# A change to a kernel

A Trainium2 kernel in Tile for eight cores. Each change is traced through the code before it is run; then its result is given, and at the end why.

## The inputs

From the reference program:

~~~python
D_MODEL = 2048
BATCH = 1
SEQ = 256
DEPTH = 1
N_META = 16
HEAD_DIM = 64
MIX_WIDTH = D_MODEL
RWKV_WIDTH = MIX_WIDTH // 2
SB_WIDTH = MIX_WIDTH - RWKV_WIDTH
RWKV_HEADS = RWKV_WIDTH // HEAD_DIM
SB_HEADS = SB_WIDTH // HEAD_DIM
DECAY_LORA = 64
ICLR_LORA = 64
GATE_LORA = 160
RWKV_COLS = 3 * RWKV_WIDTH + DECAY_LORA + ICLR_LORA + GATE_LORA
SB_COLS = 3 * SB_WIDTH
IN_COLS = RWKV_COLS + SB_COLS
D_FF = ((8 * D_MODEL // 3 + 255) // 256) * 256
CONV_WIDTH = 3
SB_BLOCK = 128
DEEPNORM_ALPHA = (2.0 * DEPTH) ** 0.25
DEEPNORM_BETA = (8.0 * DEPTH) ** -0.25
LN_EPS = 1e-5
GN_EPS = 64e-5
RMS_EPS = 1e-6
kernel_name = "hymba_rwkv7_stickbreak_deepnorm_convffn"
_first_inputs = setup_float32
_narrow_inputs = setup_float32
~~~

The reference program's inputs, by name, type and shape, before any split over the cores:

~~~text
x: bfloat16 [1, 256, 2048]
meta_tokens: bfloat16 [16, 2048]
emb_ln_g: bfloat16 [2048]
emb_ln_b: bfloat16 [2048]
w_in: bfloat16 [1, 2048, 6432]
rwkv_mu: bfloat16 [1, 3360]
rwkv_w0: bfloat16 [1, 1024]
rwkv_w2: bfloat16 [1, 64, 1024]
rwkv_a0: bfloat16 [1, 1024]
rwkv_a2: bfloat16 [1, 64, 1024]
rwkv_g2: bfloat16 [1, 160, 1024]
rwkv_k_k: bfloat16 [1, 1024]
rwkv_k_a: bfloat16 [1, 1024]
rwkv_r_k: bfloat16 [1, 16, 64]
rwkv_gn_g: bfloat16 [1, 1024]
rwkv_gn_b: bfloat16 [1, 1024]
sb_norm_g: bfloat16 [1, 1024]
w_out: bfloat16 [1, 2048, 2048]
ln1_g: bfloat16 [1, 2048]
ln1_b: bfloat16 [1, 2048]
ffn_w_up: bfloat16 [1, 2048, 11264]
ffn_conv_w: bfloat16 [1, 3, 5632]
ffn_conv_b: bfloat16 [1, 5632]
ffn_w_down: bfloat16 [1, 5632, 2048]
ln2_g: bfloat16 [1, 2048]
ln2_b: bfloat16 [1, 2048]
~~~

## The kernel

This version passes the check below.

~~~python
import math
import ml_dtypes
import numpy as np
import concourse.bass as bass
import concourse.tile as tile
from concourse import mybir
AF = mybir.ActivationFunctionType
OP = mybir.AluOpType
BF = mybir.dt.bfloat16
F32 = mybir.dt.float32
GR = [list(range(8))]
T = 272
T0 = 14
N1 = T - T0
ALPHA = 2.0 ** 0.25
LAM = math.exp(-0.5)
CH = [(0, 96), (96, 192), (192, 272)]
D_FF = 5632
FF = 704
def input_shard_spec():
    A = ("core_a", "core_b", "hbm")
    return {
        "rwkv_w0": (None, A), "rwkv_a0": (None, A), "rwkv_k_k": (None, A), "rwkv_k_a": (None, A),
        "rwkv_gn_g": (None, A), "rwkv_gn_b": (None, A), "sb_norm_g": (None, A),
        "rwkv_w2": (None, None, A), "rwkv_a2": (None, None, A), "rwkv_g2": (None, None, A),
        "rwkv_r_k": (None, A, None), "w_out": (None, None, A),
        "ffn_conv_w": (None, None, A), "ffn_conv_b": (None, A), "ffn_w_down": (None, A, None),
    }
class _Consts:
    def __init__(self):
        self.cols, self.off, self.n = [], {}, 0
    def add(self, name, a):
        b = np.zeros((128, a.shape[1]), np.float32)
        b[: a.shape[0]] = a
        self.off[name] = (self.n, a.shape[1])
        self.cols.append(b)
        self.n += a.shape[1]
    def table(self):
        return np.concatenate(self.cols, axis=1)
def _consts():
    i = np.arange(128)
    c = _Consts()
    blk = (i[:, None] // 64 == i[None, :] // 64).astype(np.float32)
    c.add("blk", blk)
    c.add("cen", np.eye(128) - blk / 64)
    c.add("blk64", blk / 64)
    c.add("ntri", -(i[:, None] >= i[None, :]).astype(np.float32))
    c.add("nones", -np.ones((128, 128)))
    s = np.arange(96)
    su = (s[:, None] < s[None, :]).astype(np.float32)
    iu = (s[:, None] <= s[None, :]).astype(np.float32)
    c.add("m4", np.concatenate([-su, iu, su, iu], axis=1))
    off = lambda m: ((s[:, None] // (2 * m) == s[None, :] // (2 * m)) & (s[:, None] // m % 2 == 1) & (s[None, :] // m % 2 == 0)).astype(np.float32)
    c.add("nm1", -off(1))
    c.add("m1t", off(1).T)
    for m in (2, 4, 8, 16, 32, 64):
        c.add("lv%d" % m, off(m) + np.eye(96))
    sel = np.zeros((128, 64))
    for p in range(128):
        for t in range(2):
            sel[p, t * 32 + 2 * (p % 16) + t] = 1
    c.add("sel", sel)
    f = _Consts()
    f.add("avg8", (i[:, None] // 8 == i[None, :] // 8) / 8.0)
    f.add("avg4", (i[:, None] % 32 == i[None, :] % 32) / 4.0)
    f.add("ones", np.ones((128, 128)))
    return c, f
def kernel(tc, ins, outs):
    _kernel(tc, ins, outs)
def _kernel(tc, ins, outs, dbg=None):
    nc = tc.nc
    V, S, G, P = nc.vector, nc.scalar, nc.gpsimd, nc.tensor
    out = outs[0]
    cb, cf = _consts()
    tab = nc.inline_tensor(cb.table().astype(ml_dtypes.bfloat16), name="ctab")
    tabf = nc.inline_tensor(cf.table().astype(np.float32), name="ftab")
    with tc.sbuf_pool(name="sb", bufs=1) as pool, tc.psum_pool(name="ps", bufs=1) as pp:
        def sb(name, shape, dt=BF, tag=None, bufs=None):
            if tag is None:
                return pool.tile(shape, dt, name=name)
            return pool.tile(shape, dt, name=name, tag=tag, bufs=bufs)
        def ps(shape=(128, 512), dt=F32, tag="ps", bufs=4):
            return pp.tile(list(shape), dt, name=tag, tag=tag, bufs=bufs)
        def dump(name, ap):
            if dbg is not None and name in dbg:
                nc.sync.dma_start(out=dbg[name][:], in_=ap)
        pid = nc.sync.partition_id()
        pidv = nc.vector.partition_id()
        pidg = nc.gpsimd.partition_id()
        X01 = sb("X01", [128, 2, 2048], tag="xf", bufs=1)
        x0, x1 = X01[:, 0, :], X01[:, 1, :]
        nc.sync.dma_start(out=x0, in_=ins["x"][0, 0:128, :])
        nc.sync.dma_start(out=x1, in_=ins["x"][0, 128:256, :])
        xm = sb("xm", [128, 256])
        nc.scalar.dma_start(out=xm[:], in_=ins["meta_tokens"][:, :].rearrange("t (c f) -> (t c) f", f=256))
        CF = sb("cf", [128, cf.n], F32)
        nc.scalar.dma_start(out=CF[:], in_=tabf[:, :])
        S.preload_act_table_set("natural_log_exp_and_others")
        w_in = ins["w_in"][0]
        wl = sb("wl", [128, 16, 288], tag="wl", bufs=1)
        nc.sync.dma_start(out=wl[:], in_=w_in[:, 3072:3360].rearrange("(k p) n -> p k n", p=128))
        W = {}
        Wall = sb("Wall", [128, 6, 16, 128], tag="big", bufs=1)
        CB = sb("cb", [128, cb.n])
        def loadw(n, o):
            W[n] = Wall[:, len(W)]
            nc.sync.dma_start(out=W[n], in_=w_in[:, bass.ds(pid * 128 + o, 128)].rearrange("(k p) n -> p k n", p=128))
        loadw("k", 1024)
        nc.sync.dma_start(out=CB[:], in_=tab[:, :])
        loadw("r", 0)
        loadw("v", 2048)
        loadw("sq", 3360)
        loadw("sk", 4384)
        loadw("sv", 5408)
        C = lambda n: CB[:, cb.off[n][0]: cb.off[n][0] + cb.off[n][1]]
        Cf = lambda n: CF[:, cf.off[n][0]: cf.off[n][0] + cf.off[n][1]]
        rA, rB, rC = sb("rA", [32, 128]), sb("rB", [32, 128]), sb("rC", [64, 128])
        idt = sb("idt", [128, 128])
        ident = idt[:]
        G.memset(ident, 1.0)
        G.affine_select(ident, ident, [[1, 128]], OP.is_equal, 0.0, base=0, channel_multiplier=-1)
        V.memset(rB[:], 0.0)
        V.memset(rC[:], 0.0)
        eps = sb("eps", [128, 4], F32)
        V.memset(eps[:, 0:1], 1e-5)
        V.memset(eps[:, 1:2], 64e-5)
        V.memset(eps[:, 2:3], 1e-6)
        V.memset(eps[:, 3:4], 8 * math.log(2.0))
        G.dma_start(out=rA[0:16, :], in_=ins["emb_ln_g"][:].rearrange("(k p) -> k p", p=128))
        G.dma_start(out=rA[16:32, :], in_=ins["emb_ln_b"][:].rearrange("(k p) -> k p", p=128))
        mu = ins["rwkv_mu"]
        G.dma_start(out=rB[0:3, :], in_=mu[0, 0:3072].rearrange("(k c) -> k c", c=1024)[:, bass.ds(pidg * 128, 128)])
        G.dma_start(out=rB[3:5, :], in_=mu[0, 3072:3328].rearrange("(k p) -> k p", p=128))
        w2a2 = sb("w2a2", [128, 128])
        G.dma_start(out=w2a2[0:64, :], in_=ins["rwkv_w2"][0])
        G.dma_start(out=w2a2[64:128, :], in_=ins["rwkv_a2"][0])
        for r, n in ((6, "rwkv_w0"), (7, "rwkv_a0"), (8, "rwkv_k_k"), (9, "rwkv_k_a")):
            G.dma_start(out=rB[r:r + 1, :], in_=ins[n][0:1, :])
        G.dma_start(out=rB[5:6, 0:32], in_=mu[0:1, 3328:3360])
        G.dma_start(out=rB[10:11, :], in_=ins["rwkv_r_k"][0:1, :, :].rearrange("a h d -> a (h d)"))
        for r, n in ((11, "rwkv_gn_g"), (12, "rwkv_gn_b"), (13, "sb_norm_g")):
            G.dma_start(out=rB[r:r + 1, :], in_=ins[n][0:1, :])
        g2 = sb("g2", [128, 2, 128])
        G.dma_start(out=g2[:, 0, :], in_=ins["rwkv_g2"][0, 0:128, :])
        G.dma_start(out=g2[0:32, 1, :], in_=ins["rwkv_g2"][0, 128:160, :])
        G.dma_start(out=rC[0:16, :], in_=ins["ln1_g"][0, :].rearrange("(k p) -> k p", p=128))
        G.dma_start(out=rC[16:32, :], in_=ins["ln1_b"][0, :].rearrange("(k p) -> k p", p=128))
        for i in range(3):
            G.dma_start(out=rC[32 + 6 * i: 37 + 6 * i, :], in_=ins["ffn_conv_w"][0, i, 0:640].rearrange("(k p) -> k p", p=128))
            G.dma_start(out=rC[37 + 6 * i: 38 + 6 * i, 0:64], in_=ins["ffn_conv_w"][0, i:i + 1, 640:704])
        G.dma_start(out=rC[50:55, :], in_=ins["ffn_conv_b"][0, 0:640].rearrange("(k p) -> k p", p=128))
        G.dma_start(out=rC[55:56, 0:64], in_=ins["ffn_conv_b"][0:1, 640:704])
        G.dma_start(out=rC[56:58, :], in_=ins["ln1_g"][0, bass.ds(pidg * 256, 256)].rearrange("(k p) -> k p", p=128))
        wo = sb("wo", [128, 16, 256])
        nc.sync.dma_start(out=wo[:], in_=ins["w_out"][0].rearrange("(k p) n -> p k n", p=128))
        wu = sb("wu", [128, 16, 1408])
        w_up = ins["ffn_w_up"][0]
        nc.sync.dma_start(out=wu[:, :, 0:704], in_=w_up[:, bass.ds(pid * FF, FF)].rearrange("(k p) n -> p k n", p=128))
        nc.sync.dma_start(out=wu[:, :, 768:1408], in_=w_up[:, bass.ds(pid * FF + D_FF, 640)].rearrange("(k p) n -> p k n", p=128))
        nc.sync.dma_start(out=wu[:, :, 704:768], in_=w_up[:, bass.ds(pid * FF + D_FF + 640, 64)].rearrange("(k p) n -> p k n", p=128))
        st = sb("st", [128, 9, 6], F32)
        mv = sb("mv", [128, 3, 2], F32)
        rstd = sb("rstd", [128, 3], F32)
        nmr = sb("nmr", [128, 3], F32)
        def rs_nm(i):
            S.activation(rstd[:, i:i + 1], mv[:, i, 1:2], AF.Ln, bias=eps[:, 0:1])
            S.activation(rstd[:, i:i + 1], rstd[:, i:i + 1], AF.Exp, scale=-0.5)
        def nrm(i, ap):
            V.scalar_tensor_tensor(nmr[:, i:i + 1], mv[:, i, 0:1], -1.0, rstd[:, i:i + 1], OP.mult, OP.mult)
            V.tensor_scalar(ap, ap, rstd[:, i:i + 1], nmr[:, i:i + 1], OP.mult, OP.add)
        V.bn_stats(st[:, 8, :], xm[:])
        V.bn_aggr(mv[:, 2, :], st[:, 8:9, :])
        me = sb("me", [128, 2], F32)
        V.tensor_copy(me[:, 0:1], mv[:, 2, 0:1])
        V.scalar_tensor_tensor(me[:, 1:2], mv[:, 2, 0:1], mv[:, 2, 0:1], mv[:, 2, 1:2], OP.mult, OP.add)
        mp = ps(tag="pz", bufs=2)
        P.matmul(mp[:, 0:2], lhsT=Cf("avg8"), rhs=me[:], start=True, stop=True)
        for c in range(4):
            V.bn_stats(st[:, c, :], x0[:, 512 * c:512 * c + 512])
        V.bn_aggr(mv[:, 0, :], st[:, 0:4, :])
        rs_nm(0)
        mm2 = sb("mm2", [128, 1], F32)
        V.tensor_copy(mv[:, 2, 0:1], mp[:, 0:1])
        V.tensor_tensor(mm2[:], mv[:, 2, 0:1], mv[:, 2, 0:1], OP.mult)
        V.tensor_tensor(mv[:, 2, 1:2], mp[:, 1:2], mm2[:], OP.subtract)
        rs_nm(2)
        for c in range(2):
            V.bn_stats(st[:, 4 + c, :], x1[:, 512 * c:512 * c + 512])
        nrm(0, x0)
        for c in range(2, 4):
            V.bn_stats(st[:, 4 + c, :], x1[:, 512 * c:512 * c + 512])
        V.bn_aggr(mv[:, 1, :], st[:, 4:8, :])
        rs_nm(1)
        S.preload_act_table_set("sigmoid_and_others")
        nrm(2, xm[:])
        rp = ps([128, 1024], BF, "pz", 2)
        P.transpose(rp[:, 0:32], rA[:], ident[0:32, 0:32])
        colA = sb("colA", [128, 32], F32)
        V.tensor_copy(colA[:], rp[:, 0:32])
        hT = sb("hT", [128, 16, T], tag="hT", bufs=1)
        pm = ps([128, 1024], BF, "pz", 2)
        for h in range(2):
            P.transpose(pm[:, 128 * h:128 * h + 128], xm[:, 128 * h:128 * h + 128], ident)
        hm = sb("hm", [128, 2, 8, 16], F32)
        gv = colA[:, 0:16].rearrange("p (c h) -> p h c", h=2)
        bv = colA[:, 16:32].rearrange("p (c h) -> p h c", h=2)
        for h in range(2):
            V.tensor_tensor(hm[:, h], pm[:, 128 * h:128 * h + 128].rearrange("p (t c) -> p c t", c=8), gv[:, h, :].unsqueeze(2).broadcast_to([128, 8, 16]), OP.mult)
            G.tensor_tensor(hT[:, h::2, 0:16], hm[:, h], bv[:, h, :].unsqueeze(2).broadcast_to([128, 8, 16]), OP.add)
        nrm(1, x1)
        pts = []
        for k4 in range(4):
            pt = ps([128, 4, 256], BF, "ps", 4)
            for kk in range(4):
                P.transpose(pt[:, kk, 0:128], x0[:, 512 * k4 + 128 * kk:512 * k4 + 128 * kk + 128], ident)
            pts.append(pt)
        for k in range(16):
            pt, kk = pts[k // 4], k % 4
            P.transpose(pt[:, kk, 128:256], x1[:, 128 * k:128 * k + 128], ident)
            if k % 2 == 0:
                V.tensor_scalar(hT[:, k, 16:T], pt[:, kk, :], colA[:, k:k + 1], colA[:, 16 + k:17 + k], OP.mult, OP.add)
            else:
                S.activation(hT[:, k, 16:T], pt[:, kk, :], AF.Identity, bias=colA[:, 16 + k:17 + k], scale=colA[:, k:k + 1])
        dump("hT", hT[:])
        rp2 = ps([128, 1024], BF, "pz", 2)
        P.transpose(rp2[:, 0:32], rB[:], ident[0:32, 0:32])
        colB = sb("colB", [128, 32], F32)
        V.tensor_copy(colB[:], rp2[:, 0:32])
        col = lambda i: colB[:, i - 64:i - 63]
        omm = sb("omm", [128, 8], F32)
        V.tensor_scalar(omm[:, 0:6], colB[:, 0:6], -1.0, 1.0, OP.mult, OP.add)
        V.tensor_scalar(omm[:, 6:7], col(73), -1.0, 1.0, OP.mult, OP.add)
        def projg(a, w, lo, n):
            for k in range(16):
                P.matmul(a[0:n, 0:T], lhsT=w[:, k, lo:lo + n], rhs=hT[:, k, :], start=k == 0, stop=k == 15)
                if k % 4 == 3:
                    yield
        def proj(w, lo, n):
            a = ps()
            for _ in projg(a, w, lo, n):
                pass
            return a
        def mix(a, i, n, name):
            t = sb(name, [128, T], F32, {"l1": "q1", "l2": "q2", "l3": "q3"}.get(name), 1)
            m = colB[0:n, i:i + 1]
            S.activation(t[0:n, :], a[0:n, 0:T], AF.Identity, scale=omm[0:n, i:i + 1])
            V.scalar_tensor_tensor(t[0:n, 1:T], a[0:n, 0:T - 1], m, t[0:n, 1:T], OP.mult, OP.add)
            return t
        yrw = sb("yrw", [128, N1])
        ysb = sb("ysb", [128, N1])
        gg = sb("gg", [128, T])
        colC = sb("colC", [128, 64], F32)
        ST = [(0, 128), (128, 256), (256, 272)]
        def side():
            qT, kT = sb("qT", [128, T]), sb("kT", [128, T])
            a = ps(tag="pz", bufs=2)
            yield from projg(a, W["sq"], 0, 128)
            S.mul(qT[:], a[:, 0:T], 0.125)
            a = ps(tag="pz", bufs=2)
            yield from projg(a, W["sk"], 0, 128)
            S.copy(kT[:], a[:, 0:T])
            vt = sb("vt", [128, 3, 128])
            for i, (s0, s1) in enumerate(ST):
                a = ps(tag="pz", bufs=2)
                for k in range(16):
                    P.matmul(a[0:s1 - s0, 0:128], lhsT=hT[:, k, s0:s1], rhs=W["sv"][:, k, :], start=k == 0, stop=k == 15)
                    if k % 8 == 7:
                        yield
                S.copy(vt[0:s1 - s0, i, :], a[0:s1 - s0, 0:128])
            lg = sb("lg", [128, 2, T])
            for j, (lo, n) in enumerate(((128, 128), (256, 32))):
                a = ps(tag="pz", bufs=2)
                yield from projg(a, wl, lo, n)
                t = mix(a, 4 + j, n, "l%d" % (2 + j))
                G.tensor_scalar(t[0:n], t[0:n], -1.0, 80.0, OP.mult, OP.min)
                S.activation(t[0:n], t[0:n], AF.Exp)
                G.tensor_scalar(t[0:n], t[0:n], 1.0, None, OP.add)
                with nc.allow_low_precision(reason="bf16 matmul operand"):
                    V.reciprocal(lg[0:n, j, :], t[0:n])
                yield
            a = ps(tag="pz", bufs=2)
            P.matmul(a[:, 0:T], lhsT=g2[:, 0, :], rhs=lg[:, 0, :], start=True, stop=False)
            P.matmul(a[:, 0:T], lhsT=g2[0:32, 1, :], rhs=lg[0:32, 1, :], start=False, stop=True)
            S.copy(gg[:], a[:, 0:T])
            a = ps([128, 1024], BF, "pz", 2)
            P.transpose(a[:, 0:64], rC[:], ident[0:64, 0:64])
            S.copy(colC[:], a[:, 0:64])
            yield
            po = ps(tag="po", bufs=1)
            for h in range(2):
                d = slice(64 * h, 64 * h + 64)
                SP = []
                for i, (s0, s1) in enumerate(ST):
                    m, n = s1 - s0, T - s0
                    z = ps(tag="pz", bufs=2)
                    P.matmul(z[0:m, 0:n], lhsT=kT[d, s0:s1], rhs=qT[d, s0:T], start=True, stop=True)
                    e = sb("e%d%d" % (h, i), [128, T], F32, "e", 2)
                    S.activation(e[0:m, 0:n], z[0:m, 0:n], AF.Abs)
                    S.activation(e[0:m, 0:n], e[0:m, 0:n], AF.Exp, scale=-1.0)
                    S.activation(e[0:m, 0:n], e[0:m, 0:n], AF.Ln, bias=1.0)
                    sp = sb("sp%d%d" % (h, i), [128, T])
                    V.scalar_tensor_tensor(sp[0:m, 0:n], z[0:m, 0:n], 0.0, e[0:m, 0:n], OP.max, OP.add)
                    G.affine_select(sp[0:m, 0:m], sp[0:m, 0:m], [[1, m]], OP.is_gt, 0.0, base=0, channel_multiplier=-1)
                    SP.append(sp)
                    yield
                AT = []
                for i, (s0, s1) in enumerate(ST):
                    m, n = s1 - s0, T - s0
                    z = ps(tag="pz", bufs=2)
                    P.matmul(z[0:m, 0:n], lhsT=kT[d, s0:s1], rhs=qT[d, s0:T], start=True, stop=False)
                    P.matmul(z[0:m, 0:n], lhsT=C("ntri")[0:m, 0:m], rhs=SP[i][0:m, 0:n], start=False, stop=i == 2)
                    for j in range(i + 1, 3):
                        j0, j1 = ST[j]
                        P.matmul(z[0:m, j0 - s0:n], lhsT=C("nones")[0:j1 - j0, 0:m], rhs=SP[j][0:j1 - j0, 0:T - j0], start=False, stop=j == 2)
                    at = sb("at%d%d" % (h, i), [128, T], BF, "at", 3)
                    S.activation(at[0:m, 0:n], z[0:m, 0:n], AF.Exp)
                    G.affine_select(at[0:m, 0:m], at[0:m, 0:m], [[1, m]], OP.is_gt, 0.0, base=0, channel_multiplier=-1)
                    AT.append(at)
                    yield
                for i, (s0, s1) in enumerate(ST):
                    m, n = s1 - s0, T - s0
                    P.matmul(po[d, s0:T], lhsT=vt[0:m, i, d], rhs=AT[i][0:m, 0:n], start=i == 0, stop=i == 2)
                yield
            osq = sb("osq", [128, T])
            S.activation(osq[:], po[:, 0:T], AF.Square)
            yield
            pv = ps(tag="pz", bufs=2)
            P.matmul(pv[:, 0:T], lhsT=C("blk64"), rhs=osq[:], start=True, stop=True)
            ors = sb("ors", [128, T], F32)
            S.activation(ors[:], pv[:, 0:T], AF.Ln, bias=eps[:, 2:3])
            S.activation(ors[:], ors[:], AF.Exp, scale=-0.5)
            V.scalar_tensor_tensor(ysb[:], po[:, T0:T], col(77), ors[:, T0:T], OP.mult, OP.mult)
            dump("ysb", ysb[:])
        sg_ = side()
        def pump(n=1):
            for _ in range(n):
                next(sg_, None)
        l1 = mix(proj(wl, 0, 128), 3, 128, "l1")
        la = sb("la", [128, T])
        S.activation(la[0:64, :], l1[0:64, :], AF.Tanh)
        V.tensor_copy(la[64:128, :], l1[64:128, :])
        ak = proj(W["k"], 0, 128)
        px = ps()
        P.matmul(px[:, 0:T], lhsT=w2a2[0:64, :], rhs=la[0:64, :], start=True, stop=True)
        sg = sb("sg", [128, T], F32)
        S.activation(sg[:], px[:, 0:T], AF.Sigmoid, bias=col(70))
        pa = ps()
        P.matmul(pa[:, 0:T], lhsT=w2a2[64:128, :], rhs=la[64:128, :], start=True, stop=True)
        aa = sb("aa", [128, T], F32)
        S.activation(aa[:], pa[:, 0:T], AF.Sigmoid, bias=col(71))
        S.preload_act_table_set("natural_log_exp_and_others")
        km = mix(ak, 1, 128, "km")
        ksq = sb("ksq", [128, T])
        S.activation(ksq[:], km[:], AF.Square, scale=col(72))
        NC = 3
        cs = sb("cs", [128, 290], F32)
        V.memset(cs[:, 0:1], 0.0)
        V.memset(cs[:, T + 1:290], 0.0)
        V.tensor_tensor_scan(cs[:, 1:T + 1], sg[:], sg[:], 0.0, OP.add, OP.bypass)
        mid = sb("mid", [128, 4], F32)
        for c, (a, b) in enumerate(CH):
            V.tensor_copy(mid[:, c:c + 1], cs[:, (a + b) // 2:(a + b) // 2 + 1])
        csm = sb("csm", [128, 2, 288], F32)
        mb = mid[:, 0:3].unsqueeze(2).broadcast_to([128, 3, 96])
        V.tensor_tensor(csm[:, 1, :].rearrange("p (c t) -> p c t", c=3), cs[:, 1:289].rearrange("p (c t) -> p c t", c=3), mb, OP.subtract)
        V.tensor_tensor(csm[:, 0, :].rearrange("p (c t) -> p c t", c=3), cs[:, 0:288].rearrange("p (c t) -> p c t", c=3), mb, OP.subtract)
        ff = sb("ff", [128, 2], F32)
        V.tensor_tensor(ff[:], mid[:, 1:3], mid[:, 0:2], OP.subtract)
        Ew, Ei, Ep = sb("Ew", [128, T], F32, "q5", 1), sb("Ei", [128, T], F32, "q6", 1), sb("Ep", [128, T], F32, "q7", 1)
        S.activation(Ei[:], csm[:, 1, 0:T], AF.Exp, scale=LAM)
        S.activation(Ep[:], csm[:, 0, 0:T], AF.Exp, scale=-LAM)
        S.activation(Ew[:], csm[:, 1, 0:T], AF.Exp, scale=-LAM)
        S.activation(ff[:], ff[:], AF.Exp, scale=-LAM)
        ar = proj(W["r"], 0, 128)
        pk = ps()
        P.matmul(pk[:, 0:T], lhsT=C("blk"), rhs=ksq[:], start=True, stop=True)
        rn = sb("rn", [128, T], F32, "q1", 1)
        V.tensor_scalar(rn[:], pk[:, 0:T], 1e-24, 65536.0, OP.max, OP.mult)
        S.activation(rn[:], rn[:], AF.Ln)
        S.activation(rn[:], rn[:], AF.Exp, scale=-0.5, bias=eps[:, 3:4])
        t1 = sb("t1", [128, T], F32)
        G.tensor_scalar(t1[:], aa[:], col(73), omm[:, 6:7], OP.mult, OP.add)
        kp = sb("kp", [128, T], F32)
        G.tensor_tensor(kp[:], km[:], t1[:], OP.mult)
        rm = mix(ar, 0, 128, "rm")
        kkn = sb("kkn", [128, T], F32)
        KR = sb("KR", [128, 2, T])
        BK = sb("BK", [128, 2, T])
        V.scalar_tensor_tensor(kkn[:], km[:], col(72), rn[:], OP.mult, OP.mult)
        V.tensor_tensor(KR[:, 0, :], kkn[:], Ep[:], OP.mult)
        V.tensor_tensor(aa[:], aa[:], Ei[:], OP.mult)
        V.tensor_tensor(BK[:, 0, :], kkn[:], aa[:], OP.mult)
        V.tensor_tensor(KR[:, 1, :], rm[:], Ew[:], OP.mult)
        V.tensor_tensor(BK[:, 1, :], kp[:], Ei[:], OP.mult)
        av_ = proj(W["v"], 0, 128)
        vm32 = mix(av_, 2, 128, "vm32")
        vm = sb("vm", [128, T])
        G.tensor_copy(vm[:], vm32[:])
        rk = sb("rk", [128, T])
        G.tensor_tensor(rk[:], rm[:], kp[:], OP.mult)
        rkw = sb("rkw", [128, 128])
        G.tensor_scalar(rkw[:], C("blk"), col(74), None, OP.mult)
        m4 = C("m4")
        GA, X, NI, TK = [], [], [], []
        for c, (a, b) in enumerate(CH):
            n = b - a
            ga = sb("ga%d" % c, [96, 2, 4, 96])
            xx = sb("xx%d" % c, [96, 2, 2, 96])
            ni = sb("ni%d" % c, [96, 2, 96])
            for h in range(2):
                d = slice(64 * h, 64 * h + 64)
                pq = ps()
                P.matmul(pq[0:n, 0:2 * n], lhsT=BK[d, 0, a:b], rhs=KR[d, :, a:b], start=True, stop=True)
                P.matmul(pq[0:n, 2 * n:4 * n], lhsT=BK[d, 1, a:b], rhs=KR[d, :, a:b], start=True, stop=True)
                V.tensor_tensor(ga[0:n, h, :, 0:n], pq[0:n, 0:4 * n].rearrange("p (g t) -> p g t", g=4), m4[0:n].rearrange("p (g t) -> p g t", g=4)[:, :, 0:n], OP.mult)
                pc = ps()
                P.matmul(pc[0:n, 0:n], lhsT=KR[d, 0, a:b], rhs=BK[d, 0, a:b], start=True, stop=True)
                V.tensor_tensor(xx[0:n, h, 0, 0:n], pc[0:n, 0:n], C("nm1")[0:n, 0:n], OP.mult)
            idb = ident[0:n, 0:n].unsqueeze(1).broadcast_to([n, 2, n])
            V.tensor_tensor(xx[0:n, :, 1, 0:n], ga[0:n, :, 0, 0:n], C("m1t")[0:n, 0:n].unsqueeze(1).broadcast_to([n, 2, n]), OP.mult)
            for z in range(2):
                G.tensor_tensor(xx[0:n, :, z, 0:n], xx[0:n, :, z, 0:n], idb, OP.add)
            G.tensor_tensor(ni[0:n, :, 0:n], ga[0:n, :, 0, 0:n], idb, OP.add)
            GA.append(ga); X.append(xx); NI.append(ni)
            pump(2)
        for c, (a, b) in enumerate(CH):
            n = b - a
            pt = ps([128, 1024], BF)
            P.transpose(pt[0:n, 0:128], vm[:, a:b], ident)
            P.transpose(pt[0:n, 128:256], BK[:, 0, a:b], ident)
            P.transpose(pt[0:n, 256:384], BK[:, 1, a:b], ident)
            tk = sb("tk%d" % c, [96, 3, 128])
            S.copy(tk[0:n].rearrange("p a b -> p (a b)"), pt[0:n, 0:384])
            TK.append(tk)
        for m in (2, 4, 8, 16, 32, 64):
            PB = []
            for c, (a, b) in enumerate(CH):
                n = b - a
                pq = ps()
                for h in range(2):
                    P.matmul(pq[0:n, h * n:h * n + n], lhsT=NI[c][0:n, h, 0:n], rhs=X[c][0:n, h, 0, 0:n], start=True, stop=True)
                pbt = sb("pb%d_%d" % (m, c), [96, 2, 96], BF, "pb%d" % c, 2)
                V.tensor_tensor(pbt[0:n, :, 0:n], pq[0:n, 0:2 * n].rearrange("p (h t) -> p h t", h=2), C("lv%d" % m)[0:n, 0:n].unsqueeze(1).broadcast_to([n, 2, n]), OP.mult)
                PB.append(pbt)
            pump(2)
            for c, (a, b) in enumerate(CH):
                n = b - a
                pbt = PB[c]
                pr = ps()
                for h in range(2):
                    P.matmul(pr[0:n, h * 2 * n:h * 2 * n + n], lhsT=X[c][0:n, h, 1, 0:n], rhs=pbt[0:n, h, 0:n], start=True, stop=True)
                    P.matmul(pr[0:n, h * 2 * n + n:h * 2 * n + 2 * n], lhsT=pbt[0:n, h, 0:n], rhs=X[c][0:n, h, 1, 0:n], start=True, stop=True)
                xn_ = sb("x%d_%d" % (m, c), [96, 2, 2, 96], BF, "xl%d" % c, 2)
                src = pr[0:n, 0:4 * n].rearrange("p (h z t) -> p h z t", h=2, z=2)
                (S.copy if c != 1 else V.tensor_copy)(xn_[0:n, :, :, 0:n], src)
                X[c] = xn_
            pump(2)
        pb = ps()
        P.matmul(pb[:, 0:T], lhsT=rkw[:], rhs=rk[:], start=True, stop=True)
        bon = sb("bon", [128, T], F32)
        V.tensor_tensor(bon[:], pb[:, 0:T], vm32[:], OP.mult)
        py = ps(tag="py", bufs=1)
        Sst = None
        for c, (a, b) in enumerate(CH):
            n = b - a
            pr = ps()
            for h in range(2):
                d = slice(64 * h, 64 * h + 64)
                P.matmul(pr[0:n, d], lhsT=GA[c][0:n, h, 2, 0:n], rhs=TK[c][0:n, 0, d], start=h == 0, stop=c == 0 and h == 1)
            if c:
                P.matmul(pr[0:n, 0:128], lhsT=KR[:, 0, a:b], rhs=Sst[:], start=False, stop=True)
            rh = sb("rh%d" % c, [96, 128])
            V.tensor_copy(rh[0:n, :], pr[0:n, 0:128])
            pu = ps()
            for h in range(2):
                d = slice(64 * h, 64 * h + 64)
                P.matmul(pu[0:n, d], lhsT=X[c][0:n, h, 1, 0:n], rhs=rh[0:n, d], start=True, stop=True)
            u = sb("u%d" % c, [96, 128])
            V.tensor_scalar(u[0:n, :], pu[0:n, 0:128], -1.0, None, OP.mult)
            for h in range(2):
                d = slice(64 * h, 64 * h + 64)
                P.matmul(py[d, a:b], lhsT=TK[c][0:n, 0, d], rhs=GA[c][0:n, h, 3, 0:n], start=True, stop=False)
                P.matmul(py[d, a:b], lhsT=u[0:n, d], rhs=GA[c][0:n, h, 1, 0:n], start=False, stop=c == 0)
            if c:
                P.matmul(py[:, a:b], lhsT=Sst[:], rhs=KR[:, 1, a:b], start=False, stop=True)
            if c < 2:
                pS = ps()
                P.matmul(pS[:, 0:128], lhsT=TK[c][0:n, 2, :], rhs=TK[c][0:n, 0, :], start=True, stop=False)
                P.matmul(pS[:, 0:128], lhsT=TK[c][0:n, 1, :], rhs=u[0:n, :], start=False, stop=True)
                s2 = sb("S%d" % c, [128, 128])
                if c == 0:
                    V.scalar_tensor_tensor(s2[:], pS[:, 0:128], ff[:, 0:1], C("blk"), OP.mult, OP.mult)
                else:
                    sf = sb("sf", [128, 128], F32)
                    V.scalar_tensor_tensor(sf[:], pS[:, 0:128], ff[:, c:c + 1], C("blk"), OP.mult, OP.mult)
                    V.scalar_tensor_tensor(s2[:], Sst[:], ff[:, c:c + 1], sf[:], OP.mult, OP.add)
                Sst = s2
        pump(100)
        yb = sb("yb", [128, T])
        S.copy(yb[:], py[:, 0:T])
        dump("yb", yb[:])
        pc = ps()
        P.matmul(pc[:, 0:T], lhsT=C("cen"), rhs=yb[:], start=True, stop=True)
        ysq = sb("ysq", [128, T])
        S.activation(ysq[:], pc[:, 0:T], AF.Square)
        pv = ps()
        P.matmul(pv[:, 0:T], lhsT=C("blk64"), rhs=ysq[:], start=True, stop=True)
        grs = sb("grs", [128, T], F32, "q2", 1)
        S.activation(grs[:], pv[:, 0:T], AF.Ln, bias=eps[:, 1:2])
        S.activation(grs[:], grs[:], AF.Exp, scale=-0.5)
        gt = sb("gt", [128, T], F32, "q3", 1)
        V.scalar_tensor_tensor(gt[:], pc[:, 0:T], col(75), grs[:], OP.mult, OP.mult)
        V.scalar_tensor_tensor(gt[:], gt[:], col(76), bon[:], OP.add, OP.add)
        V.tensor_tensor(yrw[:], gt[:, T0:T], gg[:, T0:T], OP.mult)
        dump("yrw", yrw[:])
        ES = sb("ES", [128, 2, 8, N1], tag="es", bufs=1)
        esb, erw = ES[:, 0], ES[:, 1]
        def allgather(dst, src, pat="R p f -> S p R f"):
            with tc.collective(replica_groups=GR, shared_outs=[dst], sems=1) as cc:
                (r,) = cc.sems
                inc = cc.remote_dma_broadcast_einops(dst, src, remote_sem=r, repeat=pat)
                cc.wait_inc(r, inc, acquire=[dst])
        with tc.collective(replica_groups=GR, shared_outs=[esb, erw], sems=2) as cc:
            r1_, r2_ = cc.sems
            i1 = cc.remote_dma_broadcast_einops(esb, ysb[:], remote_sem=r1_, repeat="R p f -> S p R f")
            i2 = cc.remote_dma_broadcast_einops(erw, yrw[:], remote_sem=r2_, repeat="R p f -> S p R f")
            cc.wait_inc(r1_, i1, acquire=[esb])
            cc.wait_inc(r2_, i2, acquire=[erw])
        wd = sb("wd", [128, 6, 2048], tag="big", bufs=1)
        nc.sync.dma_start(out=wd[:, 0:5, :], in_=ins["ffn_w_down"][0, 0:640, :].rearrange("(k p) n -> p k n", p=128))
        nc.sync.dma_start(out=wd[0:64, 5, :], in_=ins["ffn_w_down"][0, 640:704, :])
        bc = {}
        for n in ("ln1_g", "ln1_b", "ln2_g", "ln2_b"):
            bc[n] = sb("bc_" + n, [128, 512])
            for g in range(4):
                nc.sync.dma_start(out=bc[n][32 * g:32 * g + 32, :], in_=ins[n][0:1, 512 * g:512 * g + 512].broadcast_to([32, 512]))
        U = sb("U", [128, 8, 2, N1 + 2], tag="wl", bufs=1)
        V.tensor_copy(U[:, :, :, N1:N1 + 1], colC[:, 0:16].rearrange("p (r m) -> p r m", m=2).unsqueeze(3))
        V.tensor_copy(U[:, :, :, N1 + 1:N1 + 2], colC[:, 16:32].rearrange("p (r m) -> p r m", m=2).unsqueeze(3))
        ub, uq, ug = sb("ub", [128, 2, N1]), sb("uq", [128, 2, N1]), sb("ug", [128, 2, N1])
        hown = sb("hown", [128, 2, N1])
        V.tensor_copy(hown[:], hT[:, bass.ds(pidv * 2, 2), T0:T])
        for m in range(2):
            a = ps()
            for k in list(range(8, 16)) + list(range(8)):
                src = erw[:, k, :] if k < 8 else esb[:, k - 8, :]
                P.matmul(a[:, 0:N1], lhsT=wo[:, k, 128 * m:128 * m + 128], rhs=src, start=k == 8, stop=k == 7)
            V.scalar_tensor_tensor(ub[:, m, :], hown[:, m, :], ALPHA, a[:, 0:N1], OP.mult, OP.add)
            S.activation(uq[:, m, :], ub[:, m, :], AF.Square)
            V.tensor_scalar(ug[:, m, :], ub[:, m, :], colC[:, 56 + m:57 + m], None, OP.mult)
        onesb = sb("onesb", [128, 1])
        V.memset(onesb[:], 1.0)
        strow = sb("strow", [1, 2 * N1], F32)
        for i, t in enumerate((ub, uq)):
            a = ps()
            for m in range(2):
                P.matmul(a[0:1, 0:N1], lhsT=onesb[:], rhs=t[:, m, :], start=m == 0, stop=m == 1)
            S.copy(strow[:, i * N1:(i + 1) * N1], a[0:1, 0:N1])
        S8 = sb("S8", [8, 2 * N1], F32)
        allgather(U[:, :, :, 0:N1], ug[:], "R p m f -> S p R m f")
        allgather(S8[:], strow[:], "R p f -> S (R p) f")
        p1, p2 = ps(), ps()
        P.matmul(p1[:, 0:N1], lhsT=Cf("ones")[0:8, :], rhs=S8[:, 0:N1], start=True, stop=True)
        P.matmul(p2[:, 0:N1], lhsT=Cf("ones")[0:8, :], rhs=S8[:, N1:2 * N1], start=True, stop=True)
        mean, rs1, mr1 = sb("mean", [128, T], F32, "q5", 1)[:, 0:N1], sb("rs1", [128, T], F32, "q6", 1)[:, 0:N1], sb("mr1", [128, T], F32, "q7", 1)[:, 0:N1]
        S.mul(mean[:], p1[:, 0:N1], 1.0 / 2048)
        S.activation(mr1[:], mean[:], AF.Square)
        V.scalar_tensor_tensor(rs1[:], p2[:, 0:N1], 1.0 / 2048, mr1[:], OP.mult, OP.subtract)
        V.tensor_scalar(rs1[:], rs1[:], 0.0, 1e-5, OP.max, OP.add)
        S.activation(rs1[:], rs1[:], AF.Ln)
        S.activation(rs1[:], rs1[:], AF.Exp, scale=-0.5)
        V.tensor_tensor(mr1[:], mean[:], rs1[:], OP.mult)
        uo = sb("uo", [128, 16, 32])
        V.tensor_copy(uo[:], U[:].rearrange("p r m f -> p (r m) f")[:, :, bass.ds(pidv * 32 + 2, 32)])
        ro = sb("ro", [1, 2, 4, 32], F32)
        for g in range(4):
            V.tensor_copy(ro[:, 0, g, :], rs1[0:1, bass.ds(pidv * 32 + 2, 32)])
            V.tensor_copy(ro[:, 1, g, :], mr1[0:1, bass.ds(pidv * 32 + 2, 32)])
        pr = ps()
        for z in range(2):
            P.matmul(pr[:, z:z + 1], lhsT=ro[:, z].rearrange("p g t -> p (g t)"), rhs=Cf("ones")[0:1, 0:1], start=True, stop=True)
        rsc = sb("rsc", [128, 2], F32)
        V.tensor_copy(rsc[:, 0:1], pr[:, 0:1])
        V.tensor_scalar(rsc[:, 1:2], pr[:, 1:2], -ALPHA, None, OP.mult)
        pr = ps()
        for g in range(4):
            for j in range(4):
                P.matmul(pr[32 * g:32 * g + 32, 128 * j:128 * j + 128], lhsT=uo[:, 4 * g + j, :], rhs=ident, start=True, stop=True)
        res = sb("res", [128, 512], F32)
        V.tensor_scalar(res[:], pr[:], rsc[:, 0:1], ALPHA, OP.mult, OP.mult)
        V.scalar_tensor_tensor(res[:], bc["ln1_g"][:], rsc[:, 1:2], res[:], OP.mult, OP.add)
        V.scalar_tensor_tensor(res[:], bc["ln1_b"][:], ALPHA, res[:], OP.mult, OP.add)
        dump("res", res[:])
        wsum = sb("wsum", [128, 6], F32)
        cw = lambda i, t: colC[:, 32 + 6 * i + t: 33 + 6 * i + t]
        V.tensor_tensor(wsum[:], colC[:, 32:38], colC[:, 38:44], OP.add)
        V.tensor_tensor(wsum[:], wsum[:], colC[:, 44:50], OP.add)
        act = sb("act", [128, 6, 256])
        Uk = U[:].rearrange("p r m f -> p (r m) f")
        def up(lo):
            a = ps()
            for k in range(16):
                P.matmul(a[:, 0:N1 + 2], lhsT=wu[:, k, lo:lo + 128], rhs=Uk[:, k, :], start=k == 0, stop=k == 15)
            return a
        for t in (5, 0, 1, 2, 3, 4):
            n = 64 if t == 5 else 128
            pg_ = up(640 if t == 5 else 128 * t)
            pv_ = pg_ if t == 5 else up(768 + 128 * t)
            go, vo = slice(0, n), (slice(64, 128) if t == 5 else slice(0, 128))
            cc_ = sb("cc%d" % t, [128, 4], F32)
            V.tensor_scalar(cc_[0:n, 0:1], pg_[go, N1:N1 + 1], -1.0, None, OP.mult)
            V.scalar_tensor_tensor(cc_[0:n, 1:2], pg_[go, N1 + 1:N1 + 2], wsum[0:n, t:t + 1], colC[0:n, 50 + t:51 + t], OP.mult, OP.add)
            V.tensor_scalar(cc_[0:n, 2:3], pv_[vo, N1:N1 + 1], -1.0, None, OP.mult)
            V.tensor_copy(cc_[0:n, 3:4], pv_[vo, N1 + 1:N1 + 2])
            gt_ = sb("gt%d" % t, [128, N1], F32, "fgt", 2)
            V.tensor_tensor(gt_[0:n], pg_[go, 0:N1], rs1[0:n], OP.mult)
            V.scalar_tensor_tensor(gt_[0:n], mr1[0:n], cc_[0:n, 0:1], gt_[0:n], OP.mult, OP.add)
            sv_ = sb("sv%d" % t, [128, 256], F32, "fsv", 2)
            S.activation(sv_[0:n], gt_[0:n, 0:256], AF.Copy, scale=cw(0, t)[0:n])
            V.scalar_tensor_tensor(sv_[0:n], gt_[0:n, 1:257], cw(1, t)[0:n], sv_[0:n], OP.mult, OP.add)
            V.scalar_tensor_tensor(sv_[0:n], gt_[0:n, 2:258], cw(2, t)[0:n], sv_[0:n], OP.mult, OP.add)
            sl_ = sb("sl%d" % t, [128, 256], F32, "fsl", 2)
            S.activation(sl_[0:n], sv_[0:n], AF.Silu, bias=cc_[0:n, 1:2])
            vt_ = sb("vt%d" % t, [128, 256], F32, "fvt", 2)
            V.tensor_tensor(vt_[0:n], pv_[vo, 2:N1], rs1[0:n, 2:N1], OP.mult)
            V.scalar_tensor_tensor(vt_[0:n], mr1[0:n, 2:N1], cc_[0:n, 2:3], vt_[0:n], OP.mult, OP.add)
            V.scalar_tensor_tensor(act[0:n, t, :], vt_[0:n], cc_[0:n, 3:4], sl_[0:n], OP.add, OP.mult)
        dump("act", act[:])
        av = act[:].rearrange("p k (m t) -> p k t m", t=2)
        wv = wd[:].rearrange("p k (g j c) -> p k j g c", g=4, j=4)
        ss = sb("ss", [128, 512], F32)
        st2 = sb("st2", [128, 4, 6], F32)
        sel = C("sel").rearrange("p (t m) -> p t m", t=2)
        PA = sb("PA", [128, 4, 2, 512], tag="hT", bufs=1)
        RE = sb("RE", [128, 4, 2, 512], tag="es", bufs=1)
        for j in range(4):
            part, recv = PA[:, j], RE[:, j]
            for t in range(2):
                a = ps()
                for i, k in enumerate((5, 0, 1, 2, 3, 4)):
                    n = 64 if k == 5 else 128
                    P.matmul(a[:], lhsT=av[0:n, k, t], rhs=wv[0:n, k, j], start=i == 0, stop=i == 5)
                (V.tensor_copy if t else S.copy)(part[:, t, :], a[:])
            with tc.collective(replica_groups=GR, shared_outs=[recv], sems=1) as cc:
                (r,) = cc.sems
                inc = cc.remote_dma_broadcast_einops(recv, part, remote_sem=r, rearrange="R (S i) t c -> S (R i) t c", sizes={"S": 8, "i": 16})
                cc.wait_inc(r, inc, acquire=[recv])
            rd = ps()
            for g in range(4):
                for t in range(2):
                    P.matmul(rd[32 * g:32 * g + 32, 0:128], lhsT=sel[:, t, :], rhs=recv[:, t, 128 * g:128 * g + 128], start=t == 0, stop=t == 1)
            V.tensor_tensor(ss[:, 128 * j:128 * j + 128], rd[:, 0:128], res[:, 128 * j:128 * j + 128], OP.add)
            V.bn_stats(st2[:, j, :], ss[:, 128 * j:128 * j + 128])
        mv2 = sb("mv2", [128, 2], F32)
        V.bn_aggr(mv2[:], st2[:])
        V.scalar_tensor_tensor(mv2[:, 1:2], mv2[:, 0:1], mv2[:, 0:1], mv2[:, 1:2], OP.mult, OP.add)
        a = ps()
        P.matmul(a[:, 0:2], lhsT=Cf("avg4"), rhs=mv2[:], start=True, stop=True)
        f4 = sb("f4", [128, 4], F32)
        V.tensor_copy(f4[:, 0:2], a[:, 0:2])
        V.scalar_tensor_tensor(f4[:, 2:3], f4[:, 0:1], f4[:, 0:1], f4[:, 1:2], OP.mult, OP.subtract)
        V.tensor_scalar(f4[:, 2:3], f4[:, 2:3], -1.0, 0.0, OP.mult, OP.max)
        S.activation(f4[:, 2:3], f4[:, 2:3], AF.Ln, bias=eps[:, 0:1])
        S.activation(f4[:, 2:3], f4[:, 2:3], AF.Exp, scale=-0.5)
        V.tensor_scalar(ss[:], ss[:], f4[:, 0:1], f4[:, 2:3], OP.subtract, OP.mult)
        V.tensor_tensor(ss[:], ss[:], bc["ln2_g"][:], OP.mult)
        yo = sb("yo", [128, 512])
        V.tensor_tensor(yo[:], ss[:], bc["ln2_b"][:], OP.add)
        fin = sb("fin", [128, 8, 512], tag="xf", bufs=1)
        allgather(fin[:], yo[:])
        ov = out[0].rearrange("(r t) (g c) -> g t r c", r=8, g=4)
        for g in range(4):
            (nc.sync if g % 2 else nc.scalar).dma_start(out=ov[g], in_=fin[32 * g:32 * g + 32, :, :])
~~~

## The check

Each version is built for the chip and then run in the instruction-level simulator with its race detector on. The run must end, and the outputs must be finite and agree with the reference within bounds. A version can fail by a data race, a semaphore race, a deadlock, NaN or inf, wrong values, a read of memory that it has not written, or a refusal by the build. The simulator fills memory that was never written with NaN and refuses most reads of bytes that still belong to an earlier tile. Tile gives a tile its slot at its first write; tiles of one tag take their slots in the order in which the code first writes them, while other ready work may be reordered; a deadlock over slots is found when the kernel is built.

## Change 1, to the kernel above

~~~diff
--- before.py
+++ after.py
@@ -92,7 +92,10 @@
         nc.sync.dma_start(out=x0, in_=ins["x"][0, 0:128, :])
         nc.sync.dma_start(out=x1, in_=ins["x"][0, 128:256, :])
         xm = sb("xm", [128, 256])
+        rA, rB, rC, rD = sb("rA", [32, 128]), sb("rB", [32, 128]), sb("rC", [64, 128]), sb("rD", [32, 128])
         nc.scalar.dma_start(out=xm[:], in_=ins["meta_tokens"][:, :].rearrange("t (c f) -> (t c) f", f=256))
+        nc.scalar.dma_start(out=rA[0:16, :], in_=ins["emb_ln_g"][:].rearrange("(k p) -> k p", p=128))
+        nc.scalar.dma_start(out=rA[16:32, :], in_=ins["emb_ln_b"][:].rearrange("(k p) -> k p", p=128))
         CF = sb("cf", [128, cf.n], F32)
         nc.scalar.dma_start(out=CF[:], in_=tabf[:, :])
         S.preload_act_table_set("natural_log_exp_and_others")
@@ -105,6 +108,29 @@
         def loadw(n, o):
             W[n] = Wall[:, len(W)]
             nc.sync.dma_start(out=W[n], in_=w_in[:, bass.ds(pid * 128 + o, 128)].rearrange("(k p) n -> p k n", p=128))
+        C = lambda n: CB[:, cb.off[n][0]: cb.off[n][0] + cb.off[n][1]]
+        Cf = lambda n: CF[:, cf.off[n][0]: cf.off[n][0] + cf.off[n][1]]
+        idt = sb("idt", [128, 128])
+        ident = idt[:]
+        G.memset(ident, 1.0)
+        G.affine_select(ident, ident, [[1, 128]], OP.is_equal, 0.0, base=0, channel_multiplier=-1)
+        V.memset(rB[:], 0.0)
+        V.memset(rC[:], 0.0)
+        V.memset(rD[:], 0.0)
+        eps = sb("eps", [128, 4], F32)
+        V.memset(eps[:, 0:1], 1e-5)
+        V.memset(eps[:, 1:2], 64e-5)
+        V.memset(eps[:, 2:3], 1e-6)
+        V.memset(eps[:, 3:4], 8 * math.log(2.0))
+        mu = ins["rwkv_mu"]
+        w2a2 = sb("w2a2", [128, 128])
+        G.dma_start(out=rB[0:3, :], in_=mu[0, 0:3072].rearrange("(k c) -> k c", c=1024)[:, bass.ds(pidg * 128, 128)])
+        G.dma_start(out=rB[3:5, :], in_=mu[0, 3072:3328].rearrange("(k p) -> k p", p=128))
+        for r, n in ((5, "rwkv_w0"), (6, "rwkv_a0"), (7, "rwkv_k_k"), (8, "rwkv_k_a")):
+            G.dma_start(out=rB[r:r + 1, :], in_=ins[n][0:1, :])
+        G.dma_start(out=w2a2[0:64, :], in_=ins["rwkv_w2"][0])
+        G.dma_start(out=w2a2[64:128, :], in_=ins["rwkv_a2"][0])
+        G.memset(Wall[0:1, 0, 0, 0:1], 0.0)
         loadw("k", 1024)
         nc.sync.dma_start(out=CB[:], in_=tab[:, :])
         loadw("r", 0)
@@ -112,34 +138,10 @@
         loadw("sq", 3360)
         loadw("sk", 4384)
         loadw("sv", 5408)
-        C = lambda n: CB[:, cb.off[n][0]: cb.off[n][0] + cb.off[n][1]]
-        Cf = lambda n: CF[:, cf.off[n][0]: cf.off[n][0] + cf.off[n][1]]
-        rA, rB, rC = sb("rA", [32, 128]), sb("rB", [32, 128]), sb("rC", [64, 128])
-        idt = sb("idt", [128, 128])
-        ident = idt[:]
-        G.memset(ident, 1.0)
-        G.affine_select(ident, ident, [[1, 128]], OP.is_equal, 0.0, base=0, channel_multiplier=-1)
-        V.memset(rB[:], 0.0)
-        V.memset(rC[:], 0.0)
-        eps = sb("eps", [128, 4], F32)
-        V.memset(eps[:, 0:1], 1e-5)
-        V.memset(eps[:, 1:2], 64e-5)
-        V.memset(eps[:, 2:3], 1e-6)
-        V.memset(eps[:, 3:4], 8 * math.log(2.0))
-        G.dma_start(out=rA[0:16, :], in_=ins["emb_ln_g"][:].rearrange("(k p) -> k p", p=128))
-        G.dma_start(out=rA[16:32, :], in_=ins["emb_ln_b"][:].rearrange("(k p) -> k p", p=128))
-        mu = ins["rwkv_mu"]
-        G.dma_start(out=rB[0:3, :], in_=mu[0, 0:3072].rearrange("(k c) -> k c", c=1024)[:, bass.ds(pidg * 128, 128)])
-        G.dma_start(out=rB[3:5, :], in_=mu[0, 3072:3328].rearrange("(k p) -> k p", p=128))
-        w2a2 = sb("w2a2", [128, 128])
-        G.dma_start(out=w2a2[0:64, :], in_=ins["rwkv_w2"][0])
-        G.dma_start(out=w2a2[64:128, :], in_=ins["rwkv_a2"][0])
-        for r, n in ((6, "rwkv_w0"), (7, "rwkv_a0"), (8, "rwkv_k_k"), (9, "rwkv_k_a")):
-            G.dma_start(out=rB[r:r + 1, :], in_=ins[n][0:1, :])
-        G.dma_start(out=rB[5:6, 0:32], in_=mu[0:1, 3328:3360])
-        G.dma_start(out=rB[10:11, :], in_=ins["rwkv_r_k"][0:1, :, :].rearrange("a h d -> a (h d)"))
-        for r, n in ((11, "rwkv_gn_g"), (12, "rwkv_gn_b"), (13, "sb_norm_g")):
-            G.dma_start(out=rB[r:r + 1, :], in_=ins[n][0:1, :])
+        G.dma_start(out=rD[0:1, :], in_=ins["rwkv_r_k"][0:1, :, :].rearrange("a h d -> a (h d)"))
+        for r, n in ((1, "rwkv_gn_g"), (2, "rwkv_gn_b"), (3, "sb_norm_g")):
+            G.dma_start(out=rD[r:r + 1, :], in_=ins[n][0:1, :])
+        G.dma_start(out=rD[4:5, 0:32], in_=mu[0:1, 3328:3360])
         g2 = sb("g2", [128, 2, 128])
         G.dma_start(out=g2[:, 0, :], in_=ins["rwkv_g2"][0, 0:128, :])
         G.dma_start(out=g2[0:32, 1, :], in_=ins["rwkv_g2"][0, 128:160, :])
@@ -168,6 +170,10 @@
         def nrm(i, ap):
             V.scalar_tensor_tensor(nmr[:, i:i + 1], mv[:, i, 0:1], -1.0, rstd[:, i:i + 1], OP.mult, OP.mult)
             V.tensor_scalar(ap, ap, rstd[:, i:i + 1], nmr[:, i:i + 1], OP.mult, OP.add)
+        for c in range(4):
+            V.bn_stats(st[:, c, :], x0[:, 512 * c:512 * c + 512])
+        V.bn_aggr(mv[:, 0, :], st[:, 0:4, :])
+        rs_nm(0)
         V.bn_stats(st[:, 8, :], xm[:])
         V.bn_aggr(mv[:, 2, :], st[:, 8:9, :])
         me = sb("me", [128, 2], F32)
@@ -175,10 +181,6 @@
         V.scalar_tensor_tensor(me[:, 1:2], mv[:, 2, 0:1], mv[:, 2, 0:1], mv[:, 2, 1:2], OP.mult, OP.add)
         mp = ps(tag="pz", bufs=2)
         P.matmul(mp[:, 0:2], lhsT=Cf("avg8"), rhs=me[:], start=True, stop=True)
-        for c in range(4):
-            V.bn_stats(st[:, c, :], x0[:, 512 * c:512 * c + 512])
-        V.bn_aggr(mv[:, 0, :], st[:, 0:4, :])
-        rs_nm(0)
         mm2 = sb("mm2", [128, 1], F32)
         V.tensor_copy(mv[:, 2, 0:1], mp[:, 0:1])
         V.tensor_tensor(mm2[:], mv[:, 2, 0:1], mv[:, 2, 0:1], OP.mult)
@@ -226,10 +228,9 @@
         P.transpose(rp2[:, 0:32], rB[:], ident[0:32, 0:32])
         colB = sb("colB", [128, 32], F32)
         V.tensor_copy(colB[:], rp2[:, 0:32])
-        col = lambda i: colB[:, i - 64:i - 63]
         omm = sb("omm", [128, 8], F32)
-        V.tensor_scalar(omm[:, 0:6], colB[:, 0:6], -1.0, 1.0, OP.mult, OP.add)
-        V.tensor_scalar(omm[:, 6:7], col(73), -1.0, 1.0, OP.mult, OP.add)
+        V.tensor_scalar(omm[:, 0:5], colB[:, 0:5], -1.0, 1.0, OP.mult, OP.add)
+        V.tensor_scalar(omm[:, 6:7], colB[:, 8:9], -1.0, 1.0, OP.mult, OP.add)
         def projg(a, w, lo, n):
             for k in range(16):
                 P.matmul(a[0:n, 0:T], lhsT=w[:, k, lo:lo + n], rhs=hT[:, k, :], start=k == 0, stop=k == 15)
@@ -240,9 +241,10 @@
             for _ in projg(a, w, lo, n):
                 pass
             return a
+        colD = sb("colD", [128, 32], F32)
         def mix(a, i, n, name):
             t = sb(name, [128, T], F32, {"l1": "q1", "l2": "q2", "l3": "q3"}.get(name), 1)
-            m = colB[0:n, i:i + 1]
+            m = colB[0:n, i:i + 1] if i < 5 else colD[0:n, 4:5]
             S.activation(t[0:n, :], a[0:n, 0:T], AF.Identity, scale=omm[0:n, i:i + 1])
             V.scalar_tensor_tensor(t[0:n, 1:T], a[0:n, 0:T - 1], m, t[0:n, 1:T], OP.mult, OP.add)
             return t
@@ -252,6 +254,10 @@
         colC = sb("colC", [128, 64], F32)
         ST = [(0, 128), (128, 256), (256, 272)]
         def side():
+            a = ps([128, 1024], BF, "pz", 2)
+            P.transpose(a[:, 0:32], rD[:], ident[0:32, 0:32])
+            V.tensor_copy(colD[:], a[:, 0:32])
+            V.tensor_scalar(omm[:, 5:6], colD[:, 4:5], -1.0, 1.0, OP.mult, OP.add)
             qT, kT = sb("qT", [128, T]), sb("kT", [128, T])
             a = ps(tag="pz", bufs=2)
             yield from projg(a, W["sq"], 0, 128)
@@ -329,7 +335,7 @@
             ors = sb("ors", [128, T], F32)
             S.activation(ors[:], pv[:, 0:T], AF.Ln, bias=eps[:, 2:3])
             S.activation(ors[:], ors[:], AF.Exp, scale=-0.5)
-            V.scalar_tensor_tensor(ysb[:], po[:, T0:T], col(77), ors[:, T0:T], OP.mult, OP.mult)
+            V.scalar_tensor_tensor(ysb[:], po[:, T0:T], colD[:, 3:4], ors[:, T0:T], OP.mult, OP.mult)
             dump("ysb", ysb[:])
         sg_ = side()
         def pump(n=1):
@@ -343,15 +349,15 @@
         px = ps()
         P.matmul(px[:, 0:T], lhsT=w2a2[0:64, :], rhs=la[0:64, :], start=True, stop=True)
         sg = sb("sg", [128, T], F32)
-        S.activation(sg[:], px[:, 0:T], AF.Sigmoid, bias=col(70))
+        S.activation(sg[:], px[:, 0:T], AF.Sigmoid, bias=colB[:, 5:6])
         pa = ps()
         P.matmul(pa[:, 0:T], lhsT=w2a2[64:128, :], rhs=la[64:128, :], start=True, stop=True)
         aa = sb("aa", [128, T], F32)
-        S.activation(aa[:], pa[:, 0:T], AF.Sigmoid, bias=col(71))
+        S.activation(aa[:], pa[:, 0:T], AF.Sigmoid, bias=colB[:, 6:7])
         S.preload_act_table_set("natural_log_exp_and_others")
         km = mix(ak, 1, 128, "km")
         ksq = sb("ksq", [128, T])
-        S.activation(ksq[:], km[:], AF.Square, scale=col(72))
+        S.activation(ksq[:], km[:], AF.Square, scale=colB[:, 7:8])
         NC = 3
         cs = sb("cs", [128, 290], F32)
         V.memset(cs[:, 0:1], 0.0)
@@ -379,14 +385,14 @@
         S.activation(rn[:], rn[:], AF.Ln)
         S.activation(rn[:], rn[:], AF.Exp, scale=-0.5, bias=eps[:, 3:4])
         t1 = sb("t1", [128, T], F32)
-        G.tensor_scalar(t1[:], aa[:], col(73), omm[:, 6:7], OP.mult, OP.add)
+        G.tensor_scalar(t1[:], aa[:], colB[:, 8:9], omm[:, 6:7], OP.mult, OP.add)
         kp = sb("kp", [128, T], F32)
         G.tensor_tensor(kp[:], km[:], t1[:], OP.mult)
         rm = mix(ar, 0, 128, "rm")
         kkn = sb("kkn", [128, T], F32)
         KR = sb("KR", [128, 2, T])
         BK = sb("BK", [128, 2, T])
-        V.scalar_tensor_tensor(kkn[:], km[:], col(72), rn[:], OP.mult, OP.mult)
+        V.scalar_tensor_tensor(kkn[:], km[:], colB[:, 7:8], rn[:], OP.mult, OP.mult)
         V.tensor_tensor(KR[:, 0, :], kkn[:], Ep[:], OP.mult)
         V.tensor_tensor(aa[:], aa[:], Ei[:], OP.mult)
         V.tensor_tensor(BK[:, 0, :], kkn[:], aa[:], OP.mult)
@@ -399,7 +405,7 @@
         rk = sb("rk", [128, T])
         G.tensor_tensor(rk[:], rm[:], kp[:], OP.mult)
         rkw = sb("rkw", [128, 128])
-        G.tensor_scalar(rkw[:], C("blk"), col(74), None, OP.mult)
+        G.tensor_scalar(rkw[:], C("blk"), colD[:, 0:1], None, OP.mult)
         m4 = C("m4")
         GA, X, NI, TK = [], [], [], []
         for c, (a, b) in enumerate(CH):
@@ -509,8 +515,8 @@
         S.activation(grs[:], pv[:, 0:T], AF.Ln, bias=eps[:, 1:2])
         S.activation(grs[:], grs[:], AF.Exp, scale=-0.5)
         gt = sb("gt", [128, T], F32, "q3", 1)
-        V.scalar_tensor_tensor(gt[:], pc[:, 0:T], col(75), grs[:], OP.mult, OP.mult)
-        V.scalar_tensor_tensor(gt[:], gt[:], col(76), bon[:], OP.add, OP.add)
+        V.scalar_tensor_tensor(gt[:], pc[:, 0:T], colD[:, 1:2], grs[:], OP.mult, OP.mult)
+        V.scalar_tensor_tensor(gt[:], gt[:], colD[:, 2:3], bon[:], OP.add, OP.add)
         V.tensor_tensor(yrw[:], gt[:, T0:T], gg[:, T0:T], OP.mult)
         dump("yrw", yrw[:])
         ES = sb("ES", [128, 2, 8, N1], tag="es", bufs=1)
~~~

### Trace

1. The hunks, in the diff's order.
 - Input hunk: `rA, rB, rC, rD` are allocated early, with `rD` new at [32, 128] bf16. The two `rA` loads move to the scalar queue.
 - Setup hunk: `C`, `Cf`, `ident`, the memsets, `eps`, the `rB` loads and `w2a2` move above `loadw("k", 1024)`. `rB` rows 5 to 8 now hold w0, a0, k_k, k_a. `G.memset(Wall[0:1, 0, 0, 0:1], 0.0)` is added.
 - Removed block: the old copies go. `rD` rows 0 to 4 receive r_k, gn_g, gn_b, sb_norm_g and the 32-wide mu tail.
 - Statistics hunks: the four `bn_stats` of `x0`, its `bn_aggr` and `rs_nm(0)` move ahead of the `xm` statistics.
 - Column hunks: `col` goes; `omm[:, 0:5]` and `omm[:, 6:7]` come from `colB`. `colD` [128, 32] F32 is allocated, and `mix` takes `colD[0:n, 4:5]` for i = 5.
 - `side()` hunk: a "pz" tile takes the transpose of `rD`; `colD` and `omm[:, 5:6]` are written there.
 - Use hunks: each `col(n)` becomes a `colB` or `colD` column.

2. Column renumbering. The old `col(i)` was `colB[:, i - 64:i - 63]`, so 70 was row 6 (w0), 71 row 7 (a0), 72 row 8 (k_k), 73 row 9 (k_a). The new rows are 5, 6, 7, 8, and the uses read `colB[:, 5:6]`, `6:7`, `7:8`, `8:9` in the same roles. Old 74 to 77 were r_k, gn_g, gn_b, sb_norm_g; the new uses are `colD` columns 0, 1, 2, 3, which match `rD` rows 0 to 3. The mu tail sits in row 4 and `mix` reads column 4. The numbering agrees throughout.

3. Rows of `rB` and `rD` that no DMA fills. `V.memset(rB[:], 0.0)` and `V.memset(rD[:], 0.0)` precede the DMA writes in the code, so the transposes `rp2` and `a[:, 0:32]` read only written bytes. `rA` needs no memset, since rows 0:16 and 16:32 are both loaded.

4. Does the added `G.memset` into `Wall` damage the k weights? It writes one bf16 at partition 0, slot 0, and `loadw("k", 1024)` then writes all of `Wall[:, 0]`. In `loadw`, `W[n] = Wall[:, len(W)]` evaluates its right side first, so the first call uses index 0. Both touch the same bytes, and Tile tracks the write after write and generates the wait. The DMA follows the memset, and the final bytes are the weights.

5. Are the moved names defined before use? `pidg` is set near the top; `C` and `Cf` close over `CB` and `CF`, which are assigned just above. `mu` is defined before its first use and is still visible for the later row 4 load of `rD`. `eps` is filled before `rs_nm(0)`. Nothing is missing.

6. Statistics order. `st[:, 0:4, :]` and `mv[:, 0, :]` serve x0; `st[:, 8, :]` and `mv[:, 2, :]` serve xm. The columns are disjoint and `rs_nm(0)` still follows its `bn_aggr`, so the swap changes no value.

7. The "pz" tag. Before `side()` its tiles are mp, rp, pm, rp2, all consumed by copies or tensor ops that come earlier in the code. The new tile in `side()` is read by `V.tensor_copy(colD[:], a[:, 0:32])` straight after its transpose, so its slot can be released for the later ones. With two slots no circular wait appears. The bf16 output has 32 contiguous elements starting at the tile's start, an even count at an aligned address, which is the form in which the Trainium skill's PSUM page says transposed elements land at their own addresses.

8. When does the body of `side()` run? It contains `yield`, so `sg_ = side()` only creates the generator. The transpose of `rD`, the copy into `colD` and the write of `omm[:, 5:6]` are traced at the first `next(sg_, None)`, which only `pump` makes. The first `pump` must therefore be found.

9. Walking the main code after `sg_ = side()`: `l1 = mix(proj(wl, 0, 128), 3, ...)`, `la`, `ak`, `px`, `sg`, `pa`, `aa`, `km`, `ksq`, `cs`, `csm`, the exponentials, `ar`, `pk`, `rn`, `t1`, `kp`, `rm`, `KR`, `BK`, `av_`, `vm`, `rk`, `rkw`. `proj` iterates `projg` and discards its yields; it does not call `pump`. No `pump` stands in this stretch. The first one is `pump(2)` at the end of trip c = 0 of `for c, (a, b) in enumerate(CH)`, which follows `GA.append(ga); X.append(xx); NI.append(ni)`.

10. Which `colD` readers come before that? The `mix` calls here use i = 3, 1, 0, 2, all below 5, so they take `colB`. But `G.tensor_scalar(rkw[:], C("blk"), colD[:, 0:1], None, OP.mult)` stands before the loop. At that point `colD` has only been allocated by `sb("colD", [128, 32], F32)`; no instruction writing it has been traced. In the version before, this line read `col(74)`, a column of `colB`, which is copied in the main code well ahead.

11. Can the scheduler rescue this by running the later copy first? Tile derives dependencies from the access history in trace order. With the read of `colD` traced first, the later `V.tensor_copy(colD[:], ...)` is at most a write after read and must follow it. No read-after-write edge exists for `rkw`. `colD` has its own tag with one slot and no earlier write, so it does not even have a slot when the read is met.

12. The other `colD` readers. `mix(a, 4 + j, ...)` at j = 1 is inside `side()` after the copy, and `omm[:, 5:6]` is written there first. `colD[:, 3:4]` for `ysb` is at the end of `side()`. `colD[:, 1:2]` and `colD[:, 2:3]` for `gt` come after `pump(100)`. Only the `rkw` read is early.

13. Weighing. The `rkw` read of `colD` ahead of any writer holds on every schedule, because it is fixed by trace order. If the read were let through, the bytes would be NaN fill, and `rkw` would carry NaN into `pb`, `bon` and `gt`. The unwritten read is met before any such spread. The rest of the change closes. The forecast is a read of memory that was never written, at `colD[:, 0:1]` in the `rkw` line.

Verdict before the run: it reads memory that it has not written, or goes out of bounds (chance of passing: 4 in 100).

### Result

The version read memory that it had not written, or went out of bounds.

~~~text
concourse.bass_interp.WorkerFailure: Worker process crashed during simulation: 1 (exit code 1), 2 (exit code 1), 3 (exit code 1), 4 (exit code 1), 5 (exit code 1), 6 (exit code 1), 7 (exit code 1), 8 (exit code 1)
Worker 1 raised RuntimeError: Attempt to read data for sbuf tensor colD_287 (id: 33) accessed memory that's uninitialized
(The other workers' errors are in this exception's `raised`, and on stderr.)
~~~

## Why change 1 failed

Another version passed the same check. Against the failing version:

~~~diff
--- before.py
+++ after.py
@@ -404,8 +404,6 @@
         G.tensor_copy(vm[:], vm32[:])
         rk = sb("rk", [128, T])
         G.tensor_tensor(rk[:], rm[:], kp[:], OP.mult)
-        rkw = sb("rkw", [128, 128])
-        G.tensor_scalar(rkw[:], C("blk"), colD[:, 0:1], None, OP.mult)
         m4 = C("m4")
         GA, X, NI, TK = [], [], [], []
         for c, (a, b) in enumerate(CH):
@@ -461,6 +459,8 @@
                 (S.copy if c != 1 else V.tensor_copy)(xn_[0:n, :, :, 0:n], src)
                 X[c] = xn_
             pump(2)
+        rkw = sb("rkw", [128, 128])
+        G.tensor_scalar(rkw[:], C("blk"), colD[:, 0:1], None, OP.mult)
         pb = ps()
         P.matmul(pb[:, 0:T], lhsT=rkw[:], rhs=rk[:], start=True, stop=True)
         bon = sb("bon", [128, T], F32)
~~~

The message names `colD` and an uninitialized read. The reader is `G.tensor_scalar(rkw[:], C("blk"), colD[:, 0:1], None, OP.mult)`, which the code issues before the loop over `CH`. The only writer, `V.tensor_copy(colD[:], a[:, 0:32])`, stands at the head of `side()`. That function contains `yield`, so `sg_ = side()` issues nothing; its body starts at the first `next(sg_, None)`, made by `pump(2)` at the end of the first trip of that loop. The read is thus issued before any write of `colD`. The dependency rule, that Tile builds RAW and WAR edges from the access history, then gives the later copy at most a write-after-read edge behind it. The old line read `col(74)` of `colB`, filled in the main code, which protected it. The message gives no instruction, but no other use of `colD` is issued before the copy, and the version that passed differs only in where these two lines stand.

The repair drops the two `rkw` lines from before the loop (hunk 1) and puts them after the level loop (hunk 2), when many `pump` calls have run. The read now follows the write and gets its dependency: a cure, not a silencing. A chip (not run) would be harmed: `rkw` would be scaled by whatever bytes lie there, and `rkw` feeds `pb` and `bon`.

The trace in hindsight. The forecast was right. Steps 8 to 10 decided it: the generator starts at the first `pump`, and the `rkw` read precedes it. Step 11 holds that no reordering rescues the read, and the result agrees.

Step 7 counts the earlier "pz" tiles as "mp, rp, pm, rp2"; recounted, that is four and all are read before `side()` runs, so it stands. Step 11's "it does not even have a slot when the read is met" rests on the slot-at-first-write rule; the version was built and failed in the simulation on uninitialized memory of `colD_287`, so in the simulation the tile had an address; the step's conclusion is unaffected. The doubts on `Wall` and the row renumbering are settled by the passing version, which keeps both.

To carry over. When a value's producer is moved into a Python generator, find the first `next` that runs it and check that every reader of the value is issued after that point.
